# A change to a kernel

A Trainium2 kernel in raw Bass. Each change is traced through the code before it is run; then its result is given, and at the end why.

## The inputs

From the reference program:

~~~python
D_MODEL = 1024
BATCH = 1
SEQ = 256
DEPTH = 2
DEC_BATCH = 1
DEC_SEQ = 64
PAST_LEN = 512
CHUNK = 64
Q_BLOCK = 128
RET_HEADS = 4
RET_DK = D_MODEL // 16
RET_DV = 2 * RET_DK
DIFF_HEADS = 4
DIFF_DH = D_MODEL // 16
DIFF_DV = 2 * DIFF_DH
D_FF = ((8 * D_MODEL // 3 + 255) // 256) * 256
ROPE_THETA = 10000.0
EPS = 1e-6
N_SUB = 3
RET_QK_W = RET_HEADS * RET_DK
RET_V_W = RET_HEADS * RET_DV
DIFF_QK_W = DIFF_HEADS * 2 * DIFF_DH
DIFF_V_W = DIFF_HEADS * DIFF_DV
IN_SIZES = (RET_QK_W, RET_QK_W, RET_V_W, RET_V_W, DIFF_QK_W, DIFF_QK_W, DIFF_V_W)
D_IN = sum(IN_SIZES)
MIX_W = RET_V_W + DIFF_V_W
kernel_name = "hybrid_retention_diffattn_streaming_step"
_drawn_inputs = setup_inputs
def setup_inputs(seed: int = 0) -> dict:
    key = jax.random.key(seed)
    ks = jax.random.split(key, 20)
    f32 = jnp.float32
    nrm = lambda k, shp, s: jax.random.normal(k, shp, f32) * s
    return {
        "x_prompt": nrm(ks[0], (BATCH, SEQ, D_MODEL), 1.0),
        "x_sample": nrm(ks[1], (DEC_BATCH, DEC_SEQ, D_MODEL), 1.0),
        "cache_k": nrm(ks[2], (DEPTH, DEC_BATCH, PAST_LEN, DIFF_HEADS, 2, DIFF_DH), 1.0),
        "cache_v": nrm(ks[3], (DEPTH, DEC_BATCH, PAST_LEN, DIFF_HEADS, DIFF_DV), 1.0),
        "state_ret": nrm(ks[4], (DEPTH, DEC_BATCH, RET_HEADS, RET_DK, RET_DV), 0.5),
        "c_prompt": nrm(ks[5], (BATCH, D_MODEL), 1.0),
        "c_sample": nrm(ks[6], (DEC_BATCH, D_MODEL), 1.0),
        "w_ada": nrm(ks[7], (DEPTH, D_MODEL, N_SUB * 3 * D_MODEL), 0.5 * D_MODEL ** -0.5),
        "b_ada": nrm(ks[8], (DEPTH, N_SUB * 3 * D_MODEL), 0.01),
        "g_norm": 1.0 + nrm(ks[9], (DEPTH, N_SUB, D_MODEL), 0.01),
        "w_ff_up": nrm(ks[10], (DEPTH, 2, D_MODEL, 2 * D_FF), D_MODEL ** -0.5),
        "w_ff_down": nrm(ks[11], (DEPTH, 2, D_FF, D_MODEL), D_FF ** -0.5),
        "w_in": nrm(ks[12], (DEPTH, D_MODEL, D_IN), D_MODEL ** -0.5),
        "w_out": nrm(ks[13], (DEPTH, MIX_W, D_MODEL), MIX_W ** -0.5),
        "g_qk": 1.0 + nrm(ks[14], (DEPTH, 2, DIFF_DH), 0.01),
        "w_lambda": nrm(ks[15], (DEPTH, 4, DIFF_DH), 0.1),
        "g_sub": 1.0 + nrm(ks[16], (DEPTH, DIFF_DV), 0.01),
    }
def setup_inputs(seed=0):
    import zlib
    import numpy as np
    out = dict(_drawn_inputs(seed))
    spreads = {}
    factors = {'g_norm': 4.153, 'g_qk': 5.415, 'w_lambda': 8.0, 'g_sub': 23.549, 'cache_k': 8.0}
    for name, (base, spread) in spreads.items():
        noise = np.random.default_rng([zlib.crc32(name.encode()), seed]).standard_normal(out[name].shape)
        drawn = base * np.exp(spread * noise) if base else spread * noise
        out[name] = __import__('jax').numpy.asarray(drawn.astype(out[name].dtype))
    for name, factor in factors.items():
        out[name] = (out[name] * factor).astype(out[name].dtype)
    return out
~~~

## The kernel

This version passes the check below. Parts that the changes do not touch are left out, as marked.

~~~python
from contextlib import ExitStack
import concourse.bass as bass
from concourse import mybir
import numpy as np
F32 = mybir.dt.float32
F32R = mybir.dt.float32r
ALU = mybir.AluOpType
ACT = mybir.ActivationFunctionType
AX = mybir.AxisListType
P = 128
EPS = 1e-6
CHUNK = 64
PAST = 512
DEPTH = 2
D = 1024
SEQ = 256
DEC = 64
TOK = SEQ + DEC
# ... lines 19 to 22 left out
HEADS = 4
DH = 64
DV = 128
ROWS = [P, P, DEC]
TILE0 = [0, P, SEQ]
# ... lines 28 to 61 left out
MIX_ORDER = [(0, 0), (1, 0), (2, 0), (0, 1), (1, 1), (2, 1)]
MIX_BANK = [0, 1, 4, 2, 3, 5]
T_ID, T_SEL = 0, 128
T_DC, T_DS, T_RC, T_RS = 136, 328, 520, 904
T_MASK, T_RET, T_QDEC, T_KDEC = 1288, 1352, 2376, 2632
T_ALL = 2648
# ... lines 68 to 105 left out
def encoder(nc, x_prompt, x_sample, cache_k, cache_v, state_ret, c_prompt, c_sample, w_ada, b_ada, g_norm,
# ... lines 107 to 122 left out
    decay64 = [float(np.exp(CHUNK * np.log1p(-np.exp2(-5.0 - h)))) for h in range(HEADS)]
    with ExitStack() as ctx:
        def sb(name, shape, dt=F32):
            return ctx.enter_context(nc.sbuf_tensor(name, shape, dt))
        def sem(name):
            return ctx.enter_context(nc.semaphore(name))
# ... lines 129 to 135 left out
        tab = sb("tab", [P, T_ALL])
        ident = tab[:, T_ID:T_ID + P]
# ... lines 138 to 143 left out
        lam_s = sb("lam_s", [P, 8])
        layer_c = sb("layer_c", [P, 4])
        gsub_c = sb("gsub_c", [P, P])
        rope_c = sb("rope_c", [P, 2, 3, 64])
        rope_s = sb("rope_s", [P, 2, 3, 64])
        rstd, std = sb("rstd", [P, TOK]), sb("std", [P, TOK])
        eps_col = sb("eps_col", [P, 1])
        table_probe = sb("table_probe", [P, 1])
        minus_half = sb("minus_half", [P, 8])
        t_buf = sb("t_buf", [P, 2, TOK])
# ... lines 154 to 159 stand in the diff
        after_g = at + 2 * FB * TOK * 4
        ada_raw = [nc.alloc_sbuf_tensor_at(f"ada_raw{s}", [P, 1024], F32, offset=after_g + 4096 * s) for s in range(RING)]
        at_rows = after_g + 4096 * RING
# ... lines 163 to 171 left out
        arena = early = nc.alloc_sbuf_tensor_at("arena", [P, arena_size], F32, offset=at)
# ... lines 173 to 179 left out
        q_nat, k_nat, v_nat = region(3, 512), region(3, 512), region(3, 512)
        rqk_nat, rv_nat, gate_nat = region(3, 512), region(3, 512), region(3, 512)
        mix_at = at + used[0] * 4
        q_t, k_t = region(HEADS, TOK), region(HEADS, TOK)
# ... lines 184 to 186 left out
        cache_t = region(4, PAST)
        probs_at = used[0]
        scratch = region(4, 512)
        region(1, 2 * 2 * (PAST + DEC) - 2048)
        nat_b = region(2, 512)
# ... lines 192 to 194 left out
        state_out = rqk_nat.rearrange("p a b -> p (a b)")[:, 0:1024].rearrange("p (a b) -> p a b", a=2)
        used[0], arena_size = 0, 2 * KB * TOKS
        arena = nc.alloc_sbuf_tensor_at("late", [P, arena_size], F32, offset=h_at)
        cache_val, state_in = region(4, PAST), region(HEADS, DV)
        probs_t, q_dec, k_dec = region(2, 5 * P), region(HEADS, DEC), region(3, 256)
        arena = early
        ps = ctx.enter_context(nc.psum_tensor("ps", [P, 8, 512], F32))
# ... lines 202 to 232 left out
        var_ready = sem("var_ready")
# ... lines 234 to 242 left out
        cache_landed, values_landed = sem("cache_landed"), sem("values_landed")
# ... lines 244 to 248 left out
        copied = sem("copied")
        turned, turn_copied = sem("turned"), sem("turn_copied")
        kdec_ready = sem("kdec_ready")
        out_landed = sem("out_landed")
        y_landed = sem("y_landed")
        scored = sem("scored")
        max_ready = sem("max_ready")
        exp_ready = sem("exp_ready")
        p_ready = sem("p_ready")
        p_turned, p_copied = sem("p_turned"), sem("p_copied")
        diff_done = sem("diff_done")
        diff_sq, diff_out = sem("diff_sq"), sem("diff_out")
        ret_scored, ret_decayed = sem("ret_scored"), sem("ret_decayed")
        ret_done, ret_sq, ret_out = sem("ret_done"), sem("ret_sq"), sem("ret_out")
        state_done, state_copied = sem("state_done"), sem("state_copied")
        mix_turned, mix_hi, mix_lo = sem("mix_turned"), sem("mix_hi"), sem("mix_lo")
        y_turned, y_copied = sem("y_turned"), sem("y_copied")
        block = ctx.enter_context(nc.Block())
        def wait_apart(eng, which, value):
            eng.wait_ge(which, value)
            eng.sem_inc(passed, 1)
# ... lines 270 to 289 left out
            return W_POOL_UP if S_UP1 + 2 <= s < S_DOWN1 or s >= S_UP2 + 2 else 0
        def mod_col(g, sub, kind, kb):
            m = (sub * 3 + kind) * KB
            return mod[:, g, bass.ds(m + kb, 1)] if not isinstance(kb, int) else mod[:, g, m + kb:m + kb + 1]
        def block_of(a, i):
            return a[:, i, :] if isinstance(i, int) else a[:, bass.ds(i, 1), :].rearrange("p a b -> p (a b)")
        def key_tiles(qt):
# ... lines 297 to 313 stand in the diff
                             (c_rows[8:16, :], c_sample.rearrange("b (k p) -> (b k) p", p=P))):
                sp.dma_start(dst, src).then_inc(const_landed, 16)
            for l in range(DEPTH):
                sp.dma_start(param_rows[0:72, l, :], b_ada[l].rearrange("(r p) -> r p", p=P)).then_inc(bias_landed, 16)
                sp.dma_start(param_rows[72:96, l, :], g_norm[l].rearrange("s (k p) -> (s k) p", p=P)).then_inc(bias_landed, 16)
            for t in range(3):
                src = x_prompt[0, t * P:(t + 1) * P, :] if t < 2 else x_sample[0]
                sp.dma_start(x_nat[0:ROWS[t], t, :], src).then_inc(x_landed, 16)
# ... lines 322 to 399 left out
        def _(pe):
# ... lines 401 to 542 left out
            def in_step(l, i, turns, between=None):
# ... lines 544 to 548 left out
                for hf in range(2):
# ... lines 550 to 554 left out
                    for kk in range(2):
# ... lines 556 to 564 left out
                        if cb == 0:
                            pe.wait_ge(hl_ready, l * 3 * KB + KB + k + 1)
# ... lines 567 to 618 stand in the diff
                for h in range(HEADS):
                    if h == HEADS - 1:
                        wait_apart(pe, banks_free, l * STEPS + S_OUT + 2)
                    for j, (o, i0) in enumerate(((0, 0), (256, P))):
                        pe.matmul(ps[:, h, o:o + SEQ - i0], rqk_t[0:DH, HEADS + h, j * P:(j + 1) * P],
# ... lines 624 to 628 left out
            def retention(l):
# ... lines 630 to 632 left out
                for h in range(HEADS):
                    hv = slice(h * DV, (h + 1) * DV)
# ... lines 635 to 637 left out
                mm.then_inc(ret_done, 1)
                for h in range(HEADS):
                    hv, hd = slice(h * DV, (h + 1) * DV), slice(h * DH, (h + 1) * DH)
# ... lines 641 to 643 left out
                mm.then_inc(state_done, 1)
            def retention_sample(l):
                wait_apart(pe, ret_out, l * 3 + 1)
                sa = att[:, 0, 1536:1792].rearrange("p (h n) -> p h n", h=HEADS)
                for h in range(HEADS):
                    hv = slice(h * DV, (h + 1) * DV)
                    pe.matmul(ps[0:DEC, 0, hv], sa[0:DEC, h, :], rv_nat[0:DEC, 2, hv], start=True, stop=False)
                    mm = pe.matmul(ps[0:DEC, 0, hv], q_dec[0:DH, h, :], state_in[0:DH, h, :], start=False, stop=True)
                mm.then_inc(ret_done, 1)
# ... lines 653 to 661 stand in the diff
                u = s % 2
                half_ready(l, s, 0, hf)
# ... lines 664 to 690 left out
            for l in range(DEPTH):
                ffn(l, 0, S_UP1)
                for i in range(IN):
                    in_step(l, i, [TURN_AT.index((i, hf)) if (i, hf) in TURN_AT else None for hf in range(2)],
# ... lines 695 to 717 stand in the diff
                banks(l, S_OUT + 1, 0)
                wait_apart(pe, mix_lo, l * 6 + 3)
                out_half(l, 0, 0)
                wait_apart(pe, diff_out, l * 3 + 3)
# ... lines 722 to 740 left out
        def _(act):
# ... lines 742 to 744 left out
            for t in range(3):
                act.wait_ge(x_turned, t + 1)
                for half in range(2):
                    last = act.activation(x[:, 4 * half:4 * half + 4, TILE0[t]:TILE0[t] + ROWS[t]],
                                          ps[:, 2 * t + half, :].rearrange("p (b r) -> p b r", b=4)[:, :, 0:ROWS[t]],
                                          ACT.Copy)
                last.then_inc(x_copied, 1)
            act.wait_ge(x_copied, 3)
            def split(l, s, j=0):
# ... lines 754 to 757 left out
                for hf in range(2):
                    act.activation(w_hi[s % 2][:, hf * w:(hf + 1) * w], raw[s % 2][:, hf * w:(hf + 1) * w],
                                   ACT.Copy).then_inc(hi_ready, 1)
            def square(count, kb, u):
                act.activation(t_buf[:, u, :], block_of(x, kb), ACT.Square).then_inc(sq_ready, 1)
            def copy_rows(group):
# ... lines 764 to 766 left out
                act.activation(ada_rows[:], ps[:, 4 + group % 2, 0:256], ACT.Copy).then_inc(rows_copied, 1)
# ... lines 768 to 820 left out
            def ffn(l, f, s0):
# ... lines 822 to 827 left out
                if f == 0:
                    act.wait_ge(lam_sums, l + 1)
                    act.activation(lam_s[:, 2:4], lam_s[:, 0:2], ACT.Exp).then_inc(lam_exp, 1)
# ... lines 831 to 840 left out
            def copy_turned(l, n, dst):
                act.wait_ge(turned, l * 16 + n + 1)
                parts, blocks, rows = dst.shape
                act.activation(dst, ps[0:parts, 6 + n % 2, 0:blocks * P].rearrange("p (b r) -> p b r", b=blocks)
                               [:, :, 0:rows], ACT.Copy).then_inc(turn_copied, 1)
            for l in range(DEPTH):
# ... lines 847 to 854 left out
                for i in range(IN):
# ... lines 856 to 867 left out
                    for t in range(3):
                        src = ps[0:ROWS[t], b + t, :]
                        if kind in (DQ, DK):
                            c = cb * 3 + t
                            if c >= 2:
                                act.wait_ge(var_ready, l * 12 + c - 1)
                            act.activation(nat_b[0:ROWS[t], c % 2, :], src, ACT.Square).then_inc(nat_sq, 1)
                        elif kind != RQK:
                            dst = {DVAL: v_nat, RV: rv_nat, RG: gate_nat}[kind]
# ... lines 877 to 941 stand in the diff
                    act.wait_ge(mix_turned, l * 6 + m + 1)
                    act.activation(mix_hi_b[:, 4 * half:4 * half + 4, TILE0[t]:TILE0[t] + ROWS[t]],
                                   ps[:, MIX_BANK[m], :].rearrange("p (b r) -> p b r", b=4)[:, :, 0:ROWS[t]],
                                   ACT.Copy).then_inc(mix_hi, 1)
                for i in range(OUT):
                    if i < OUT - 1:
                        split(l, S_OUT + i + 2)
                    for m in (2 * i, 2 * i + 1):
                        n = (l * 3 + 1) * KB + m
                        scale_head(l * 3 + 2, m)
                        act.wait_ge(sq_used, KB + n - 1)
                        act.activation(t_buf[:, m % 2, :], x[:, m, :], ACT.Square).then_inc(sq_ready, 1)
# ... lines 954 to 956 left out
            for t in range(3):
                act.wait_ge(y_turned, t + 1)
                act.activation(x_nat[0:ROWS[t], t, :], ps[0:ROWS[t], 2 * t:2 * t + 2, :].rearrange("p a b -> p (a b)"),
                               ACT.Copy).then_inc(y_copied, 1)
        @block.vector
        def _(dve):
# ... lines 963 to 971 left out
            def split(l, s, j=0):
                nn = l * (STEPS // 2) + s // 2 + j
                w = half_cols(s)
                for hf in range(2):
                    dve.wait_ge(hi_ready, 4 * nn + 2 * (s % 2) + hf + 1)
                    cols = slice(hf * w, (hf + 1) * w - hf * pool_cols(s))
                    dve.tensor_tensor(w_lo[s % 2][:, cols], raw[s % 2][:, cols], w_hi[s % 2][:, cols], ALU.subtract)\
                        .then_inc(lo_ready, 1)
            def take(group):
# ... lines 981 to 984 left out
                dve.tensor_tensor(mod[:, :, m].rearrange("p g (j c) -> p g c j", c=2),
                                  ps[:, 7, 0:16].rearrange("p (c g j) -> p g c j", c=2, g=2),
                                  bias_t[:, layer, m].rearrange("p (j c) -> p c j", c=2).unsqueeze(1)
                                  .to_broadcast([P, 2, 2, 4]), ALU.add).then_inc(mod_taken, 1)
                dve.drain()
                if what == 1:
                    gain = gain_t[:, layer, sub * KB:(sub + 1) * KB].unsqueeze(1).to_broadcast([P, 2, KB])
                    dve.tensor_tensor(mod[:, :, m], mod[:, :, m], gain, ALU.mult)
                    dve.drain()
                elif what == 2 and sub != 1:
                    dve.tensor_scalar(mod[:, :, m], mod[:, :, m], 0.5, None, ALU.mult)
                    dve.drain()
# ... lines 997 to 1111 left out
            def add_eps(sums, width):
                dve.tensor_scalar(sums, sums, width * EPS, None, ALU.add).then_inc(var_ready, 1)
# ... lines 1114 to 1142 left out
            for l in range(DEPTH):
# ... lines 1144 to 1151 left out
                for i in range(IN):
# ... lines 1153 to 1162 left out
                    if kind in (DQ, DK):
# ... lines 1164 to 1169 left out
                        for t in range(3):
# ... lines 1171 to 1178 left out
                            if t < 2:
                                dve.drain()
                            else:
                                dve.drain().then_inc(banks_free, 1)
# ... lines 1183 to 1189 left out
                    elif kind == RQK:
                        for t in range(3):
                            rows = ROWS[t]
                            src = ps[0:rows, b + t, :].rearrange("p (q n w) -> p q n w", q=2, n=HEADS)
# ... lines 1194 to 1201 left out
                            dve.tensor_tensor(rqk_nat[0:rows, t, :], rqk_nat[0:rows, t, :], nat_a[0:rows, t % 2, :],
                                              ALU.add).then_inc(nat_ready, 1)
                            dve.drain()
                    else:
                        wait_apart(dve, copied, l * 9 + {DVAL: 3, RG: 6, RV: 9}[kind])
                    if kind not in (DQ, DK):
                        dve.drain().then_inc(banks_free, 1)
                dve.wait_ge(state_landed, 16 * l + 16)
                for t in range(3):
                    rows = ROWS[t]
                    kd = tab[0:rows, T_KDEC + 4 * t:T_KDEC + 4 * t + 4].unsqueeze(2).to_broadcast([rows, HEADS, DH])
                    last = dve.tensor_tensor(k_dec[0:rows, t, :].rearrange("p (n w) -> p n w", n=HEADS),
                                             rqk_nat[0:rows, t, 256:512].rearrange("p (n w) -> p n w", n=HEADS),
                                             kd, ALU.mult)
                last.then_inc(kdec_ready, 1)
# ... lines 1217 to 1219 left out
                dve.tensor_tensor(pa[:, :, 0:SEQ], ps[:, 0:4, 0:SEQ], rd, ALU.mult)
                dve.tensor_tensor(pa[:, :, SEQ:SEQ + P], ps[:, 0:4, SEQ:SEQ + P], rd[:, :, 0:P], ALU.mult)
                dve.tensor_tensor(att[0:DEC, 0, 1536:1792].rearrange("p (h n) -> p h n", h=HEADS),
                                  ps[0:DEC, 6, 0:4 * DEC].rearrange("p (h n) -> p h n", h=HEADS),
                                  rd[0:DEC, :, 0:DEC], ALU.mult)
# ... lines 1225 to 1233 stand in the diff
                    power_back(l * 12 + 7 + t, sums, DV ** 0.5)
                    for h in range(HEADS):
                        hv = slice(h * DV, (h + 1) * DV)
                        last = dve.scalar_tensor_tensor(gate_nat[0:rows, t, hv], ps[0:rows, RET_BANK[t], hv],
                                                        sums[:, h:h + 1], gate_nat[0:rows, t, hv],
# ... lines 1239 to 1326 stand in the diff
                        diff_scale(2)
                    dve.wait_ge(mix_hi, l * 6 + m + 1)
                    tok = slice(TILE0[t], TILE0[t] + ROWS[t])
                    dve.tensor_tensor(mix_lo_b[:, 4 * half:4 * half + 4, tok],
                                      ps[:, MIX_BANK[m], :].rearrange("p (b r) -> p b r", b=4)[:, :, 0:ROWS[t]],
                                      mix_hi_b[:, 4 * half:4 * half + 4, tok], ALU.subtract).then_inc(mix_lo, 1)
                for i in range(OUT):
                    s = S_OUT + i
                    dve.wait_ge(step_done, l * STEPS + s + 3)
                    for m in range(2):
                        update(l, s, 0, 2 * (s % 2) + m, 1, 2 * i + m, 0)
                    dve.drain().then_inc(banks_free, 1)
# ... lines 1339 to 1348 left out
        def _(pool):
# ... lines 1350 to 1353 left out
            def split(l, s, j=0):
# ... lines 1355 to 1357 left out
                cols = slice(2 * w - pool_cols(s), 2 * w)
# ... lines 1359 to 1364 left out
            def add_squares(n, kb):
# ... lines 1366 to 1368 left out
                pool.drain()
# ... lines 1370 to 1386 left out
            def power(l, n, cols, rows):
                pool.wait_ge(var_ready, l * 12 + n + 1)
                v = small[0:rows, cols]
                pool.tensor_tensor(v, v, minus_half[0:rows, 0:cols.stop - cols.start], ALU.pow).then_inc(pow_ready, 1)
            def store(dst, src, done):
                pool.dma_start(dst, src).then_inc(done, 16)
            for l in range(DEPTH):
# ... lines 1394 to 1410 left out
                for t in range(3):
                    kd, vd = (kp_d, vp_d) if t < 2 else (ks_d, vs_d)
                    r = slice(t * P, (t + 1) * P) if t < 2 else slice(0, DEC)
                    store(kd[l, r, :], k_nat[0:ROWS[t], t, :], out_landed)
                    store(vd[l, r, :], v_nat[0:ROWS[t], t, :], out_landed)
                for n in range(6):
                    if n == 3:
# ... lines 1418 to 1424 stand in the diff
                ffn(l, 1, S_UP2)
            for t in range(3):
                pool.wait_ge(y_copied, t + 1)
# ... lines 1428 to 1445 left out
    for i, shape in enumerate(_OUTS):
# ... lines 1447 to 1450 left out
~~~

## The check

Each version is built for the chip and then run in the instruction-level simulator with its race detector on. The run must end, and the outputs must be finite and agree with the reference within bounds. A version can fail by a data race, a semaphore race, a deadlock, NaN or inf, wrong values, a read of memory that it has not written, or a refusal by the build. The simulator fills memory that was never written with NaN and refuses most reads of bytes that still belong to an earlier tile.

## Change 1, to the kernel above

~~~diff
--- before.py
+++ after.py
@@ -154,6 +154,8 @@
         f_buf = sb("f_buf", [P, 2, TOK])
         small = sb("small", [P, 64])
         shift_w = sb("shift_w", [P, 2, 2, 2])
+        unit_s = sb("unit_s", [P, 2, 40])
+        unit_e = sb("unit_e", [P, 3, 4])
         at = (nc.sbuf_base + 31) // 32 * 32
         g_hi = nc.alloc_sbuf_tensor_at("g_hi", [P, FB, TOK], F32R, offset=at)
         g_lo = nc.alloc_sbuf_tensor_at("g_lo", [P, FB, TOK], F32R, offset=at + FB * TOK * 4)
@@ -297,17 +299,31 @@
             if qt < 2:
                 return [(t * P, P, v_nat[:, t, :]) for t in range(qt + 1)]
             return [(t * P, P, cache_val[:, t, :]) for t in range(4)] + [(PAST, DEC, v_nat[:, 2, :])]
-        DIFF_TILES, DIFF_BANK = (1, 0, 2), (7, 0, 7)
+        DIFF_TILES, DIFF_BANK = (1, 0, 2), (7, 1, 7)
+        UNITS = ((1, (0, 1)), (1, (2, 3)), (0, (0, 1, 2, 3)), (2, (0, 1)), (2, (2, 3)))
+        NU = len(UNITS)
         RET_BANK = (0, 1, 0)
         def head_sums(n, rows):
             o = 48 + 4 * (n % 4)
             return small[0:rows, o:o + HEADS]
         def score_bank(n):
-            return 4 if n % 2 == 0 else 2 if n < 8 else 0
-        def prob_tile(n, rows):
-            w = PAST + DEC
-            o = (n % 2) * 2 * w
-            return arena[0:rows, probs_at + o:probs_at + o + 2 * w].rearrange("p (c k) -> p c k", c=2)
+            return 4 if n % 2 == 0 else 2
+        def unit_keys(n):
+            qt = UNITS[n][0]
+            return (qt + 1) * P if qt < 2 else PAST
+        def prob_tile(n):
+            qt, heads = UNITS[n]
+            w = 512 if qt < 2 else PAST + DEC
+            o = probs_at + (n % 2) * 2 * (PAST + DEC)
+            return arena[:, o:o + 2 * w].rearrange("p (c k) -> p c k", c=2)
+        def head_probs(n, j):
+            w = unit_keys(n)
+            return prob_tile(n)[:, :, j * w:(j + 1) * w] if UNITS[n][0] < 2 else prob_tile(n)
+        def unit_cols(n, what):
+            nv = 2 * len(UNITS[n][1]) if UNITS[n][0] < 2 else 2
+            o = {"max": 0, "bias": 8, "sum": 16, "own_max": 24, "own_sum": 26, "rec": 28, "ratio": 32}[what]
+            nv = {"rec": nv // 2, "ratio": nv // 2}.get(what, nv)
+            return unit_s[:, n % 2, o:o + nv]
         @block.sync
         def _(sp):
             for dst, src in ((tab[:, 0:T_DC], tables[:, 0:T_DC]), (c_rows[0:8, :], c_prompt.rearrange("b (k p) -> (b k) p", p=P)),
@@ -567,52 +583,69 @@
                         for out, tok in outs:
                             mm = pe.matmul(out, h_lo[:, k, tok], wh, start=False, stop=(k == KB - 1))
                 mm.then_inc(step_done, 1)
-            def scores(l, qt, h, n):
-                rows = ROWS[qt]
+            def scores(l, n):
+                qt, heads = UNITS[n]
                 if n >= 2:
-                    wait_apart(pe, exp_ready, l * 12 + n - 1)
-                if n == 9:
-                    wait_apart(pe, diff_out, l * 3 + 2)
-                for c in range(2):
-                    cs = slice(c * DH, (c + 1) * DH)
-                    q = q_t[cs, h, TILE0[qt]:TILE0[qt] + rows]
-                    k, keys = (k_t, (qt + 1) * P) if qt < 2 else (cache_t, PAST)
-                    mm = pe.matmul(ps[0:rows, score_bank(n) + c, 0:keys], q, k[cs, h, 0:keys], start=True, stop=True)
+                    wait_apart(pe, exp_ready, l * NU + n - 1)
+                bank, keys = score_bank(n), unit_keys(n)
+                for j, h in enumerate(heads):
+                    for c in range(2):
+                        cs = slice(c * DH, (c + 1) * DH)
+                        if qt < 2:
+                            out = ps[:, bank + c, j * keys:(j + 1) * keys]
+                        else:
+                            out = ps[j * DEC:(j + 1) * DEC, bank + c, 0:keys]
+                        pe.matmul(out, q_t[cs, h, TILE0[qt]:TILE0[qt] + ROWS[qt]],
+                                  (k_t if qt < 2 else cache_t)[cs, h, 0:keys], start=True, stop=(qt == 2))
+                    if qt < 2:
+                        for c in range(2):
+                            mm = pe.matmul(ps[:, bank + c, (j + 1) * keys - CHUNK:(j + 1) * keys], ident,
+                                           tab[:, T_MASK:T_MASK + CHUNK], start=False, stop=True)
                 if qt < 2:
                     mm.then_inc(scored, 1)
-            def own_scores(l, h, n):
-                wait_apart(pe, exp_ready, l * 12 + n)
-                for c in range(2):
-                    cs = slice(c * DH, (c + 1) * DH)
-                    mm = pe.matmul(ps[0:DEC, 2 + c, 0:DEC], q_t[cs, h, SEQ:TOK], k_t[cs, h, SEQ:TOK],
-                                   start=True, stop=True)
+            def own_scores(l, n):
+                wait_apart(pe, diff_out, l * 3 + 1)
+                for j, h in enumerate(UNITS[n][1]):
+                    for c in range(2):
+                        cs = slice(c * DH, (c + 1) * DH)
+                        mm = pe.matmul(ps[j * DEC:(j + 1) * DEC, DIFF_BANK[2], 256 + c * DEC:256 + (c + 1) * DEC],
+                                       q_t[cs, h, SEQ:TOK], k_t[cs, h, SEQ:TOK], start=True, stop=True)
                 mm.then_inc(scored, 1)
-            def turn_probs(l, qt, h, n):
-                rows = ROWS[qt]
-                wait_apart(pe, p_ready, l * 12 + n + 1)
+            def turn_probs(l, n):
+                qt, heads = UNITS[n]
+                wait_apart(pe, p_ready, l * NU + n + 1)
                 if n >= 1:
-                    wait_apart(pe, p_copied, l * 12 + n)
+                    wait_apart(pe, p_copied, l * NU + n)
                 else:
                     wait_apart(pe, state_copied, l * 2 + 2)
-                pr = prob_tile(n, rows)
-                for i, (o, w, _) in enumerate(key_tiles(qt)):
-                    mm = pe.transpose(ps[0:w, 6, i * P:i * P + rows] if rows == P else
-                                      ps[0:w, 6, i * DEC:i * DEC + rows], pr[:, 0, o:o + w], ident[0:rows, 0:rows])
+                for i in range(4):
+                    mm = pe.transpose(ps[:, 6, i * P:(i + 1) * P], prob_tile(n)[:, 0, i * P:(i + 1) * P], ident)
+                if qt == 2:
+                    mm = pe.transpose(ps[0:DEC, DIFF_BANK[2], 384:512], prob_tile(n)[:, 0, PAST:PAST + DEC], ident)
                 mm.then_inc(p_turned, 1)
-            def weigh(l, qt, h, n):
-                rows = ROWS[qt]
-                wait_apart(pe, p_copied, l * 12 + n + 1)
-                if n == 4:
-                    wait_apart(pe, ret_out, l * 3 + 3)
-                if n == 8:
-                    wait_apart(pe, diff_out, l * 3 + 1)
+            def weigh(l, n):
+                qt, heads = UNITS[n]
+                wait_apart(pe, p_copied, l * NU + n + 1)
+                if n == 2:
+                    wait_apart(pe, ret_out, l * 3 + 2)
+                if n == 3:
                     wait_apart(pe, values_landed, 16 * l + 16)
-                kt = key_tiles(qt)
-                for i, (o, w, v) in enumerate(kt):
-                    mm = pe.matmul(ps[0:rows, DIFF_BANK[n // 4], h * DV:(h + 1) * DV],
-                                   probs_t[0:w, n % 2, i * rows:(i + 1) * rows],
-                                   v[0:w, h * DV:(h + 1) * DV], start=(i == 0), stop=(i == len(kt) - 1))
-                if h == HEADS - 1:
+                bank = DIFF_BANK[DIFF_TILES.index(qt)]
+                if qt < 2:
+                    for j, h in enumerate(heads):
+                        for i in range(qt + 1):
+                            o = (j * (qt + 1) + i) * P
+                            mm = pe.matmul(ps[:, bank, h * DV:(h + 1) * DV], probs_t[:, n % 2, o:o + P],
+                                           v_nat[:, i, h * DV:(h + 1) * DV], start=(i == 0), stop=(i == qt))
+                else:
+                    u = n - 3
+                    for i in range(5):
+                        w, v = (P, cache_val[:, i, :]) if i < 4 else (DEC, v_nat[:, 2, :])
+                        for j, h in enumerate(heads):
+                            mm = pe.matmul(ps[j * DEC:(j + 1) * DEC, bank, u * DV:(u + 1) * DV],
+                                           probs_t[0:w, n % 2, i * P + j * DEC:i * P + (j + 1) * DEC],
+                                           v[0:w, h * DV:(h + 1) * DV], start=(i == 0), stop=(i == 4))
+                if n in (1, 2, 4):
                     mm.then_inc(diff_done, 1)
             def ret_scores(l):
                 wait_apart(pe, banks_free, l * STEPS + S_OUT)
@@ -653,9 +686,12 @@
             def mix_turn(l, m):
                 t, half = MIX_ORDER[m]
                 for b in range(4):
-                    mm = pe.transpose(ps[:, MIX_BANK[m], b * P:b * P + ROWS[t]],
-                                      (gate_nat, q_nat)[half][0:ROWS[t], t, b * P:(b + 1) * P],
-                                      ident[0:ROWS[t], 0:ROWS[t]])
+                    rows = slice(0, ROWS[t])
+                    src = (gate_nat, q_nat)[half][rows, t, b * P:(b + 1) * P]
+                    if m == 5:
+                        rows = slice(b % 2 * DEC, b % 2 * DEC + DEC)
+                        src = q_nat[rows, 2, b // 2 * P:(b // 2 + 1) * P]
+                    mm = pe.transpose(ps[:, MIX_BANK[m], b * P:b * P + ROWS[t]], src, ident[rows, rows])
                 mm.then_inc(mix_turned, 1)
             def out_half(l, i, hf):
                 s = S_OUT + i
@@ -695,23 +731,23 @@
                             (lambda: select(FFN_GROUPS[l, 0][-1])) if i == 0 else None)
                 pe.wait_ge(turn_copied, l * 16 + 16)
                 ret_scores(l)
-                units = [(qt, h) for qt in DIFF_TILES for h in range(HEADS)]
-                scores(l, *units[0], 0)
+                scores(l, 0)
                 pe.wait_ge(ret_decayed, l + 1)
-                scores(l, *units[1], 1)
+                scores(l, 1)
                 retention(l)
-                for n, (qt, h) in enumerate(units):
-                    turn_probs(l, qt, h, n)
-                    if n + 2 < 12 and n != 7:
-                        scores(l, *units[n + 2], n + 2)
-                    weigh(l, qt, h, n)
-                    if n == 7:
-                        scores(l, *units[n + 2], n + 2)
-                    if 8 <= n + 2 < 12:
-                        own_scores(l, units[n + 2][1], n + 2)
+                for n in range(NU):
+                    turn_probs(l, n)
+                    if n == 3:
+                        own_scores(l, 4)
+                    if n + 2 < NU:
+                        scores(l, n + 2)
+                    weigh(l, n)
+                    if n == 1:
+                        retention_sample(l)
                     if n == 2:
-                        retention_sample(l)
-                wait_apart(pe, exp_ready, l * 12 + 12)
+                        own_scores(l, 3)
+                wait_apart(pe, ret_out, l * 3 + 3)
+                wait_apart(pe, diff_out, l * 3 + 2)
                 for m in range(5):
                     mix_turn(l, m)
                 banks(l, S_OUT, 0)
@@ -877,65 +913,54 @@
                             act.activation(dst[0:ROWS[t], t, :], src, ACT.Silu if kind == RG else ACT.Copy)\
                                 .then_inc(copied, 1)
                 def exps(n):
-                    qt = DIFF_TILES[n // 4]
-                    rows, sm = ROWS[qt], 16 * (n % 2)
-                    act.wait_ge(max_ready, l * 12 + n + 1)
-                    pr = prob_tile(n, rows)
+                    qt, heads = UNITS[n]
+                    act.wait_ge(max_ready, l * NU + n + 1)
+                    bank, keys = score_bank(n), unit_keys(n)
                     for c in range(2):
-                        bias = small[0:rows, sm + 4 + c:sm + 5 + c]
-                        keys = (qt + 1) * P if qt < 2 else PAST
-                        last = act.activation(pr[:, c, 0:keys], ps[0:rows, score_bank(n) + c, 0:keys], ACT.Exp, bias=bias,
-                                              scale=DH ** -0.5, accum_out=small[0:rows, sm + 8 + c:sm + 9 + c])
+                        for j in range(len(heads) if qt < 2 else 1):
+                            v = c * len(heads) + j if qt < 2 else c
+                            bias = unit_cols(n, "bias")[:, v:v + 1]
+                            last = act.activation(head_probs(n, j)[:, c, 0:keys], ps[:, bank + c, j * keys:(j + 1) * keys],
+                                                  ACT.Exp, bias=bias, scale=DH ** -0.5,
+                                                  accum_out=unit_cols(n, "sum")[:, v:v + 1])
                         if qt == 2:
-                            last = act.activation(pr[:, c, PAST:PAST + DEC], ps[0:rows, 2 + c, 0:DEC], ACT.Exp,
-                                                  bias=bias, scale=DH ** -0.5,
-                                                  accum_out=small[0:rows, sm + 10 + c:sm + 11 + c])
+                            last = act.activation(prob_tile(n)[:, c, PAST:PAST + DEC],
+                                                  ps[:, DIFF_BANK[2], 256 + c * DEC:256 + (c + 1) * DEC], ACT.Exp,
+                                                  bias=bias, scale=DH ** -0.5, accum_out=unit_cols(n, "own_sum")[:, c:c + 1])
                     last.then_inc(exp_ready, 1)
-                def head_squares(n, rows, slot, bank):
-                    sums = head_sums(n, rows)
-                    for h in range(HEADS):
-                        hv = slice(h * DV, (h + 1) * DV)
-                        last = act.activation(nat_b[0:rows, slot, hv], ps[0:rows, bank, hv], ACT.Square,
-                                              accum_out=sums[:, h:h + 1])
-                    return last
+                def head_square(n, rows, bank, cols):
+                    act.wait_ge(var_ready, l * 12 + 6 + n - 1)
+                    return act.activation(nat_b[0:rows, n % 2, 0:cols], ps[0:rows, bank, 0:cols], ACT.Square)
                 def diff_square(i):
-                    rows = ROWS[DIFF_TILES[i]]
                     act.wait_ge(diff_done, l * 3 + i + 1)
-                    if i == 0:
-                        act.wait_ge(ret_out, l * 3 + 3)
-                    else:
-                        act.wait_ge(diff_out, l * 3 + i)
-                    head_squares(3 + i, rows, 0, DIFF_BANK[i]).then_inc(diff_sq, 1)
+                    head_square(3 + i, P, DIFF_BANK[i], 512 if i < 2 else 256).then_inc(diff_sq, 1)
                 def ret_square(t):
-                    head_squares(t, ROWS[t], t % 2, RET_BANK[t]).then_inc(ret_sq, 1)
+                    head_square(t, ROWS[t], RET_BANK[t], 512).then_inc(ret_sq, 1)
+                def copy_probs(n):
+                    act.wait_ge(p_turned, l * NU + n + 1)
+                    last = act.activation(probs_t[:, n % 2, 0:512], ps[:, 6, :], ACT.Copy)
+                    if UNITS[n][0] == 2:
+                        last = act.activation(probs_t[0:DEC, n % 2, 512:640], ps[0:DEC, DIFF_BANK[2], 384:512], ACT.Copy)
+                    last.then_inc(p_copied, 1)
                 exps(0)
+                exps(1)
                 act.wait_ge(ret_done, l * 2 + 1)
                 ret_square(0)
                 ret_square(1)
                 act.wait_ge(state_done, l + 1)
                 act.activation(state_out[0:DH, 0, :], ps[0:DH, 6, :], ACT.Copy).then_inc(state_copied, 1)
-                for n in range(12):
-                    qt = DIFF_TILES[n // 4]
-                    if n == 0:
-                        exps(1)
-                    act.wait_ge(p_turned, l * 12 + n + 1)
-                    kt, rows = key_tiles(qt), ROWS[qt]
-                    full = len(kt) - (qt == 2)
-                    last = act.activation(probs_t[:, n % 2, 0:full * rows], ps[:, 6, 0:full * rows], ACT.Copy)
-                    if qt == 2:
-                        last = act.activation(probs_t[0:DEC, n % 2, full * rows:(full + 1) * rows],
-                                              ps[0:DEC, 6, full * rows:(full + 1) * rows], ACT.Copy)
-                    last.then_inc(p_copied, 1)
-                    if n == 7:
-                        diff_square(1)
-                    if 0 < n < 11:
-                        exps(n + 1)
-                    if n == 3:
-                        act.wait_ge(ret_done, l * 2 + 2)
-                        act.wait_ge(ret_out, l * 3 + 1)
-                        ret_square(2)
-                    if n == 5:
-                        diff_square(0)
+                copy_probs(0)
+                exps(2)
+                copy_probs(1)
+                act.wait_ge(ret_done, l * 2 + 2)
+                ret_square(2)
+                diff_square(0)
+                copy_probs(2)
+                diff_square(1)
+                exps(3)
+                copy_probs(3)
+                exps(4)
+                copy_probs(4)
                 diff_square(2)
                 ready_sqrt()
                 for m, (t, half) in enumerate(MIX_ORDER):
@@ -1225,9 +1250,15 @@
                 dve.tensor_tensor(q_dec[0:DH], rqk_t[0:DH, 0:HEADS, SEQ:TOK],
                                   tab[0:DH, T_QDEC:T_QDEC + 256].rearrange("p (h n) -> p h n", h=HEADS),
                                   ALU.mult).then_inc(ret_decayed, 1)
+                def sums_of(n, rows, heads):
+                    sums = head_sums(n, rows)[:, 0:heads]
+                    dve.tensor_reduce(sums, nat_b[0:rows, n % 2, 0:heads * DV].rearrange("p (n w) -> p n w", n=heads),
+                                      AX.X, ALU.add)
+                    dve.drain()
+                    return sums
                 def ret_sums(t):
                     dve.wait_ge(ret_sq, l * 3 + t + 1)
-                    add_eps(head_sums(t, ROWS[t]), DV)
+                    add_eps(sums_of(t, ROWS[t], HEADS), DV)
                 def ret_scale(t):
                     rows = ROWS[t]
                     sums = head_sums(t, rows)
@@ -1239,88 +1270,84 @@
                                                         ALU.mult, ALU.mult)
                     last.then_inc(ret_out, 1)
                 def diff_sums(i):
-                    rows = ROWS[DIFF_TILES[i]]
                     dve.wait_ge(diff_sq, l * 3 + i + 1)
-                    add_eps(head_sums(3 + i, rows), DV)
+                    heads = 4 if i < 2 else 2
+                    sums = sums_of(3 + i, P, heads)
+                    dve.tensor_tensor(sums, sums, unit_e[:, i, 0:heads], ALU.add).then_inc(var_ready, 1)
                 def diff_scale(i):
-                    qt = DIFF_TILES[i]
-                    rows = ROWS[qt]
-                    sums = head_sums(3 + i, rows)
+                    heads = 4 if i < 2 else 2
+                    sums = head_sums(3 + i, P)
                     power_back(l * 12 + 10 + i, sums)
-                    for h in range(HEADS):
+                    for h in range(heads):
                         hv = slice(h * DV, (h + 1) * DV)
-                        last = dve.scalar_tensor_tensor(q_nat[0:rows, qt, hv], ps[0:rows, DIFF_BANK[i], hv],
-                                                        sums[:, h:h + 1], gsub_c[0:rows, :],
-                                                        ALU.mult, ALU.mult)
+                        last = dve.scalar_tensor_tensor(q_nat[:, DIFF_TILES[i], hv], ps[:, DIFF_BANK[i], hv],
+                                                        sums[:, h:h + 1], gsub_c[:], ALU.mult, ALU.mult)
                     last.then_inc(diff_out, 1)
                 def maxima(n):
-                    qt = DIFF_TILES[n // 4]
-                    rows, sm = ROWS[qt], 16 * (n % 2)
-                    dve.wait_ge(scored, l * 12 + n + 1)
-                    keys = (qt + 1) * P if qt < 2 else PAST
-                    src = ps[0:rows, score_bank(n):score_bank(n) + 2, 0:keys]
+                    qt, heads = UNITS[n]
+                    dve.wait_ge(scored, l * NU + n + 1)
+                    bank, keys = score_bank(n), unit_keys(n)
+                    mx = unit_cols(n, "max")
                     if qt < 2:
-                        m = tab[0:rows, T_MASK:T_MASK + 64].unsqueeze(1).to_broadcast([rows, 2, 64])
-                        last = src[:, :, keys - CHUNK:keys]
-                        dve.tensor_tensor(last, last, m, ALU.add)
+                        dve.tensor_reduce(mx.rearrange("p (c h) -> p c h", c=2),
+                                          ps[:, bank:bank + 2, :].rearrange("p c (h k) -> p c h k", k=keys), AX.X, ALU.max)
+                    else:
+                        own = unit_cols(n, "own_max")
+                        dve.tensor_reduce(mx, ps[:, bank:bank + 2, :], AX.X, ALU.max)
+                        dve.tensor_reduce(own, ps[:, DIFF_BANK[2], 256:384].rearrange("p (c k) -> p c k", c=2), AX.X, ALU.max)
                         dve.drain()
-                    dve.tensor_reduce(small[0:rows, sm:sm + 2], src, AX.X, ALU.max)
+                        dve.tensor_tensor(mx, mx, own, ALU.max)
+                    dve.drain()
+                    dve.tensor_scalar(unit_cols(n, "bias"), mx, -DH ** -0.5, None, ALU.mult).then_inc(max_ready, 1)
+                def combine(n):
+                    qt, heads = UNITS[n]
+                    dve.wait_ge(exp_ready, l * NU + n + 1)
+                    sums, rec, ratio = unit_cols(n, "sum"), unit_cols(n, "rec"), unit_cols(n, "ratio")
                     if qt == 2:
-                        dve.tensor_reduce(small[0:rows, sm + 2:sm + 4], ps[0:rows, 2:4, 0:DEC], AX.X, ALU.max)
+                        dve.tensor_tensor(sums, sums, unit_cols(n, "own_sum"), ALU.add)
                         dve.drain()
-                        dve.tensor_tensor(small[0:rows, sm:sm + 2], small[0:rows, sm:sm + 2],
-                                          small[0:rows, sm + 2:sm + 4], ALU.max)
+                    nv = sums.shape[1] // 2
+                    dve.reciprocal(rec, sums[:, nv:2 * nv])
+                    e = DIFF_TILES.index(qt)
+                    first = heads[0] if qt < 2 else n - 3
+                    dve.scalar_tensor_tensor(unit_e[:, e, first:first + nv], sums[:, 0:nv], DV * EPS, sums[:, 0:nv],
+                                             ALU.mult, ALU.mult)
                     dve.drain()
-                    dve.tensor_scalar(small[0:rows, sm + 4:sm + 6], small[0:rows, sm:sm + 2], -DH ** -0.5, None,
-                                      ALU.mult).then_inc(max_ready, 1)
+                    dve.scalar_tensor_tensor(ratio, sums[:, 0:nv], lam_s[:, 5:6], rec, ALU.mult, ALU.mult)
+                    dve.drain()
+                    for j in range(nv):
+                        pr = head_probs(n, j)
+                        last = dve.scalar_tensor_tensor(pr[:, 0, :], pr[:, 1, :], ratio[:, j:j + 1], pr[:, 0, :],
+                                                        ALU.mult, ALU.add)
+                    last.then_inc(p_ready, 1)
                 maxima(0)
-                for n in range(12):
-                    qt, h = DIFF_TILES[n // 4], n % 4
-                    rows, sm = ROWS[qt], 16 * (n % 2)
-                    keys = (qt + 1) * P if qt < 2 else PAST + DEC
-                    dve.wait_ge(exp_ready, l * 12 + n + 1)
-                    sums, rec = small[0:rows, sm + 8:sm + 10], small[0:rows, sm + 12:sm + 14]
-                    if qt == 2:
-                        dve.tensor_tensor(sums, sums, small[0:rows, sm + 10:sm + 12], ALU.add)
-                        dve.drain()
-                    dve.reciprocal(rec, sums)
-                    dve.drain()
-                    dve.tensor_scalar(rec[:, 1:2], rec[:, 1:2], lam_s[0:rows, 5:6], None, ALU.mult)
-                    pr = prob_tile(n, rows)
-                    dve.tensor_scalar(pr[:, 0, 0:keys], pr[:, 0, 0:keys], rec[:, 0:1], None, ALU.mult)
-                    dve.drain()
-                    dve.scalar_tensor_tensor(pr[:, 0, 0:keys], pr[:, 1, 0:keys], rec[:, 1:2], pr[:, 0, 0:keys],
-                                             ALU.mult, ALU.add).then_inc(p_ready, 1)
-                    if n == 7:
-                        diff_sums(1)
-                    if n + 1 < 12:
-                        maxima(n + 1)
-                    if n == 0:
-                        dve.wait_ge(state_done, l + 1)
-                        for hh in range(HEADS):
-                            hv = slice(hh * DV, (hh + 1) * DV)
-                            last = dve.scalar_tensor_tensor(state_out[0:DH, 1, hv], state_in[0:DH, hh, :], decay64[hh],
-                                                            ps[0:DH, 7, hv], ALU.mult, ALU.add)
-                        last.then_inc(state_copied, 1)
-                        ret_sums(0)
-                    if n == 1:
-                        ret_scale(0)
-                        dve.drain()
-                        ret_sums(1)
-                    if n == 2:
-                        ret_scale(1)
-                    if n == 3:
-                        ret_sums(2)
-                    if n == 4:
-                        ret_scale(2)
-                    if n == 5:
-                        diff_sums(0)
-                    if n == 6:
-                        diff_scale(0)
-                        dve.drain()
-                    if n == 7:
-                        diff_scale(1)
-                        dve.drain()
+                maxima(1)
+                combine(0)
+                ret_sums(0)
+                ret_sums(1)
+                dve.wait_ge(state_done, l + 1)
+                for hh in range(HEADS):
+                    hv = slice(hh * DV, (hh + 1) * DV)
+                    last = dve.scalar_tensor_tensor(state_out[0:DH, 1, hv], state_in[0:DH, hh, :], decay64[hh],
+                                                    ps[0:DH, 7, hv], ALU.mult, ALU.add)
+                last.then_inc(state_copied, 1)
+                combine(1)
+                maxima(2)
+                ret_scale(0)
+                ret_scale(1)
+                ret_sums(2)
+                diff_sums(0)
+                combine(2)
+                diff_scale(0)
+                dve.drain()
+                ret_scale(2)
+                diff_sums(1)
+                maxima(3)
+                combine(3)
+                maxima(4)
+                diff_scale(1)
+                dve.drain()
+                combine(4)
                 diff_sums(2)
                 for m, (t, half) in enumerate(MIX_ORDER):
                     if m == 3:
@@ -1418,7 +1445,7 @@
                         wait_apart(pool, state_copied, l * 2 + 2)
                         for part, dst in ((0, sp_d), (1, ss_d)):
                             store(dst[l], state_out[0:DH, part, :].rearrange("p (h e) -> p h e", h=HEADS), out_landed)
-                    power(l, 6 + n, slice(48 + 4 * (n % 4), 52 + 4 * (n % 4)), ROWS[n] if n < 3 else ROWS[DIFF_TILES[n - 3]])
+                    power(l, 6 + n, slice(48 + 4 * (n % 4), (52 if n < 5 else 50) + 4 * (n % 4)), ROWS[n] if n < 3 else P)
                 for kb in range(1, KB):
                     add_squares(KB + (l * 3 + 1) * KB, kb)
                 pool.wait_ge(out_landed, l * 128 + 128)
~~~

### Trace

1. Hunks.
- New SBUF tensors `unit_s` [P,2,40], `unit_e` [P,3,4].
- `DIFF_BANK` (7,1,7); five `UNITS` replace twelve; `score_bank` 4,2,4,2,4; new `prob_tile`, `head_probs`, `unit_cols`.
- PE `scores`, `own_scores`, `turn_probs`, `weigh`: several heads per bank, mask by matmul, own scores in bank 7 columns 256:384, fifth transpose in bank 7 columns 384:512.
- `mix_turn` m=5 reads packed `q_nat`.
- PE order; final waits `ret_out`, `diff_out`.
- ACT: `exps`, `head_square` into `nat_b`, `copy_probs`, new order.
- DVE: `sums_of`, `diff_sums`, `diff_scale`, `maxima`, `combine`, new order.
- Pool `power`: columns and rows.

2. PE order, l=0: scores0, scores1, retention, turn0, scores2, weigh0, turn1, scores3, weigh1, retention_sample, turn2, scores4, weigh2, own3, turn3, own4, weigh3, turn4, weigh4.

3. `scored` counts. Increments come from scores0, 1, 2, own3, own4: values 1 to 5, and `maxima(n)` waits for n+1. Five per layer equals `NU`. `diff_done` rises at n=1, 2, 4, still three per layer.

4. Mask accumulation. Unit 0, bank 4: head 0 scores with `start=True` into 0:256, the mask with `start=False` into 192:256, then head 1 `start=True` into 256:512 and its mask into 448:512. The Trainium skill (PSUM — Partial Sum Buffer) says a first matmul clears the bits, not the data, of the whole bank on the quadrants written. Each mask follows its own head's score before the next clear, so it adds. Unit 2 repeats this four times with keys=128. In `weigh` for qt=2, j=0 and j=1 sit in quadrants 0-1 and 2-3 and are independent; no other first matmul enters bank 7 inside that loop.

5. Deadlock? ACT `exps(2)` needs `max_ready` 3, from `maxima(2)` after `combine(1)`; scores2 needs `exp_ready` 1 only. ACT `copy_probs(1)` needs turn1, which needs `p_ready` 2 and `p_copied` 1, both earlier. `ret_square(2)` needs `ret_done` 2, from retention_sample, which needs `ret_out` 1 from `ret_scale(0)`; that needs Pool's power 6, whose `var_ready` 7 comes from `ret_sums(0)`. `var_ready` order: ret0=7, ret1=8, ret2=9, diff0=10, diff1=11, diff2=12, as `power(l, 6+n)` expects. Turn2 needs `combine(2)`, after `diff_sums(0)`, which needs weigh1: issued before turn2. own3 needs `diff_scale(0)`, which needs power 9, after Pool's `state_copied` 2 wait, met early. `maxima(4)` needs own4, behind turn3, which needs `combine(3)`, earlier on DVE. No cycle appears.

6. `nat_b` slots. `head_square(n)` waits `var_ready` ≥ 5+n. For n=2: 7, so `ret_sums(0)` has reduced slot 0; n=3: 8 (slot 1); n=4: 9; n=5: 10. Each slot's last reader is done, since `sums_of` drains before the increment.

7. `head_sums` slots. n=4 reuses columns 48:52 after `ret_scale(0)`, n=5 reuses 52:54 after `ret_scale(1)`; `diff_scale(0)` and its `dve.drain()` lie between. Pool's power 11 takes `slice(52, 54)`, matching two heads.

8. `unit_s` and `unit_e`. Columns max 0:8, bias 8:16, sum 16:24, own 24:28, rec 28:32, ratio 32:36 fit 40. `exps(2)` rewrites sum slot 0 after `max_ready` 3, which follows `combine(0)` and drains. `exps(4)` likewise follows `combine(2)`. `unit_e[:,0,0:4]` is written by combines 0 and 1 before `diff_sums(0)`; row 1 by combine 2; row 2 columns 0, 1 by combines 3 and 4. Drains separate each from its read. Values: output is S0 times the normalised one, and eps becomes DV·EPS·S0², which is consistent.

9. Probability tiles. Slot size 1152; qt<2 uses 1024. `exps(2)` overwrites slot 0 that turn0 read: ACT's `copy_probs(0)` waited `p_turned` 1. `exps(3)` follows `copy_probs(1)`, `exps(4)` follows `copy_probs(2)`. All 512 columns transposed are written by `exps`.

10. Banks 0, 1, 2-5. retention_sample writes bank 0 after `ret_out` 1. weigh2 writes bank 1 after `ret_out` 2, and ACT's `ret_square(1)` is behind that chain. `diff_square(1)` precedes `diff_scale(1)` through `diff_sq`. scores3 waits `exp_ready` 2 and scores4 waits 3, each covering the previous `maxima` too. `ret_scale(2)` reads bank 0 before `mix_turn` 0 by `ret_out` 3. The dropped `exp_ready` wait is implied by turn4's `p_ready` 5.

11. Bank 7, first uses. weigh0 follows turn0's `state_copied` 2. own3 writes 256:384 after `diff_out` 1, when `diff_scale(0)` has read the bank. turn3 writes 384:512 after `p_ready` 4, so `maxima(3)` and `exps(3)` have read 256:384. These are ordered.

12. Bank 7 at n=3. Does anything order own4 against `copy_probs(3)`? PE runs `turn_probs(l, 3)`, which increments `p_turned` to 4, then at once `own_scores(l, 4)`. Its only wait is `wait_apart(pe, diff_out, l * 3 + 1)`, already met for own3. It writes `ps[0:DEC, 7, 256:384]` and `ps[64:128, 7, 256:384]`. ACT's `copy_probs(3)` waits `p_turned` 4, copies bank 6, then reads `ps[0:DEC, DIFF_BANK[2], 384:512]`: bank 7, quadrants 0-1. No wait on `scored` precedes that read, and PE first waits `p_copied` 4 in weigh3, after own4. The Trainium skill (PSUM — Partial Sum Buffer) states that two engines in one bank and quadrant collide even at disjoint columns. This pair is unordered.

13. Next trip on bank 7. weigh3, released by `p_copied` 4, writes `ps[0:128, 7, 0:128]` in ten matmuls. DVE `maxima(4)`, released by `scored` 5 from own4, reduces `ps[:, 7, 256:384]`; ACT `exps(4)` reads the same columns after `max_ready` 5. Neither waits on weigh3, which increments nothing (`if n in (1, 2, 4)`), and weigh3 waits on neither. `maxima(4)` and `copy_probs(3)` are a further unordered DVE/ACT pair in bank 7. ACT and DVE first reduce or copy other banks, while weigh3 and `maxima(4)` are released close together, so overlap in time is likely. By bytes these accesses are disjoint. How finely the race detector tracks PSUM, the Trainium skill does not say.

14. Legality. Column tiles at partition 64 and the `ident[64:128, 64:128]` transpose in `mix_turn` m=5 start at allowed positions. In `own_scores`, c=0 (rows 0:64) and c=1 (rows 64:128) are different row tiles writing the same bank and quadrants back to back, where the earlier code used banks 2 and 3. The Trainium skill (PSUM — Partial Sum Buffer) names this as a collision that software must prevent, and no wait stands between them; own3 meets it first. `mix_turn` m=5 alternates row tiles into bank 5 in the same way. Each DVE operation has at most one PSUM input. Growth in SBUF is 368 bytes per partition.

15. m=5 mapping. Block b is head b: unit u=b//2 at columns u·128, rows (b%2)·64, as weigh writes and `diff_scale(2)` copies. It matches.

16. Weighing. Counts, values and SBUF ordering close. Bank 7 holds several unordered pairs on every schedule: the row tiles of own3, own4 against `copy_probs(3)`, weigh3 against `maxima(4)` and `exps(4)`. All are at disjoint columns, so a detector that goes by bytes would let the version pass. By the bank rule they are conflicts, and the forecast is a data race in PSUM bank 7 in layer 0.

Verdict before the run: it fails with a data race (chance of passing: 42 in 100).

### Result

The version failed with a data race.

~~~text
PsumBankConflict: PSUM bank conflict (core 0): PE WRITE(ps) and the earlier PE WRITE(ps) both use PSUM bank 7, partitions 0-31, and nothing orders them: the earlier instruction is PE instruction #2509 and engine PE is only synchronized with PE instructions through #2500. PSUM collision: two Tensor Engine matmuls from different row tiles (stationary operands at SBUF partitions 0 and 64, tiling mode 64x64) write the same PSUM bank quadrant (partitions 0-63 and 0-63) without ordering. The PE array runs different row tiles of one tiling mode concurrently; on trn2 this is NRT error 1004 (PSUM_COLLISION) at 4 or more fp32 columns per matmul and silently wrong sums at 1-2 columns.
Prior Instruction I-4199 :  PE Matmult out=[dt.float32@ps_set+3840:[[4096, 64], [1, 64]]] in=[dt.float32@arena_73_set+10752:[[22320, 64], [1, 64]], dt.float32@arena_73_set+9472:[[22320, 64], [1, 64]]] start_tensor_calc=True stop_tensor_calc=True tile_size=(64, 64) tile_position=(0, 0) 
Current Instruction I-4200 :  PE Matmult out=[dt.float32@ps_set+3904:[[4096, 64], [1, 64]]] in=[dt.float32@arena_73_set+1439232:[[22320, 64], [1, 64]], dt.float32@arena_73_set+1437952:[[22320, 64], [1, 64]]] start_tensor_calc=True stop_tensor_calc=True tile_size=(64, 64) tile_position=(64, 0) 
~~~

## Trying a fix

Step 14 found it: I-4199 and I-4200 are `own_scores` with c=0 and c=1, row tiles (0, 0) and (64, 0), both in bank 7. `mix_turn` m=5 repeats the slip in bank 5; steps 12 and 13 name further bank 7 pairs. Each needs a completion wait.

~~~diff
--- before.py
+++ after.py
@@ -255,4 +255,5 @@
         y_landed = sem("y_landed")
         scored = sem("scored")
+        own_first = sem("own_first")
         max_ready = sem("max_ready")
         exp_ready = sem("exp_ready")
@@ -606,6 +607,11 @@
             def own_scores(l, n):
                 wait_apart(pe, diff_out, l * 3 + 1)
-                for j, h in enumerate(UNITS[n][1]):
-                    for c in range(2):
+                if n == 4:
+                    wait_apart(pe, p_copied, l * NU + 4)
+                for c in range(2):
+                    if c == 1:
+                        mm.then_inc(own_first, 1)
+                        wait_apart(pe, own_first, l * 3 + n - 2)
+                    for j, h in enumerate(UNITS[n][1]):
                         cs = slice(c * DH, (c + 1) * DH)
                         mm = pe.matmul(ps[j * DEC:(j + 1) * DEC, DIFF_BANK[2], 256 + c * DEC:256 + (c + 1) * DEC],
@@ -631,4 +637,5 @@
                 if n == 3:
                     wait_apart(pe, values_landed, 16 * l + 16)
+                    wait_apart(pe, exp_ready, l * NU + 5)
                 bank = DIFF_BANK[DIFF_TILES.index(qt)]
                 if qt < 2:
@@ -686,5 +693,8 @@
             def mix_turn(l, m):
                 t, half = MIX_ORDER[m]
-                for b in range(4):
+                for b in (0, 2, 1, 3) if m == 5 else range(4):
+                    if m == 5 and b == 1:
+                        mm.then_inc(own_first, 1)
+                        wait_apart(pe, own_first, l * 3 + 3)
                     rows = slice(0, ROWS[t])
                     src = (gate_nat, q_nat)[half][rows, t, b * P:(b + 1) * P]
~~~

Each change of row tile now waits for the previous group, three counts per layer. own4 waits for `copy_probs(3)`, and weigh3 for `exps(4)`, so `maxima(4)` is covered too. No cycle arises: `exps(4)` needs scores4 and own4, both ahead of weigh3 on PE. One semaphore is added. The remaining risk is a wrong value or a hazard in a left-out line, reached only now. Chance of passing: 77 in 100.

The patched version passed the check.

The pass confirms the set of added waits, not each alone; it was not run on a chip. The patch cures the fault and keeps the packing, but gives up weigh3's overlap with `maxima(4)` and `exps(4)`, and own4's with `copy_probs(3)`. "Each needs a completion wait" is too strong: `own_scores` could give each row tile its own bank, and `mix_turn` m=5 could use two full-height transposes of `q_nat`, with the copies out of bank 5 changed to the new layout. The call of `mix_turn` with m=5, on which the third count of `own_first` per layer rests, stands in left-out lines.

## Why change 1 failed

The page that step 14 cites gives the rule: different row tiles may not write one bank and quadrant at once, even at disjoint columns, and software must order them. The kernel before the change wrote `ps[0:DEC, 2 + c, 0:DEC]`, one bank per row tile, so no wait was needed.

A chip would be harmed: the message names error 1004 at 4 or more fp32 columns, and these matmuls write 64.

The trace in hindsight. Step 14 decided it, with "own3 meets it first", and step 16 listed it first among the bank 7 pairs. The message settles the doubt of steps 13 and 16 for this pair: its columns are disjoint, and the checker still objects by bank and quadrant. The failing run reported none of the pairs of steps 12 and 13, nor the `mix_turn` m=5 pair. The patched version orders them all, so its pass does not show which of them the checker would have reported.

To carry over. When a change packs matmul outputs into one PSUM bank, or moves operands to other partitions, compare the start partitions of the stationary operands: different row tiles of one tiling mode that write the same bank and quadrant need a completion wait or an explicit drain between them, whatever their columns, unless they are given separate banks or quadrants, or one row tile.
